# A change to a kernel

A Trainium2 kernel in raw Bass. Each change is traced through the code before it is run; then its result is given, and at the end why.

## The inputs

From the reference program:

~~~python
D_MODEL = 1024
BATCH = 1
SEQ = 512
DEPTH = 2
N_META = 16
CHUNK = 128
Q_BLOCK = 128
CONV_W = 256
CONV_K = 3
RET_HEADS = 4
RET_DK = 64
RET_DV = 64
MLA_HEADS = 8
MLA_NOPE = 64
MLA_ROPE = 32
MLA_V = 64
MLA_QK = MLA_NOPE + MLA_ROPE
Q_LORA = 256
KV_LORA = 128
MIX_OUT = CONV_W + RET_HEADS * RET_DV + MLA_HEADS * MLA_V
D_FF = 4 * D_MODEL
ROPE_BASE = 10000.0
NORM_EPS = 1e-6
IN_SIZES = (CONV_W, CONV_W, CONV_W,
            RET_HEADS * RET_DK, RET_HEADS * RET_DK, RET_HEADS * RET_DV, RET_HEADS * RET_DV,
            Q_LORA, KV_LORA, MLA_ROPE)
D_IN = sum(IN_SIZES)
kernel_name = "hymba_conv_retention_mla_hybrid"
_drawn_inputs = setup_inputs
def setup_inputs(seed: int = 0) -> dict:
    key = jax.random.key(seed)
    ks = jax.random.split(key, 16)
    nrm = jax.random.normal
    def gain(k, shape):
        return 1.0 + 0.02 * nrm(k, shape, jnp.float32)
    return {
        "x": nrm(ks[0], (BATCH, SEQ, D_MODEL), jnp.float32),
        "meta_tokens": nrm(ks[1], (N_META, D_MODEL), jnp.float32),
        "attn_norm_g": gain(ks[2], (DEPTH, D_MODEL)),
        "w_in": nrm(ks[3], (DEPTH, D_MODEL, D_IN), jnp.float32) * D_MODEL ** -0.5,
        "conv_w": nrm(ks[4], (DEPTH, CONV_K, CONV_W), jnp.float32) * CONV_K ** -0.5,
        "ret_gn_g": gain(ks[5], (DEPTH, RET_HEADS, RET_DV)),
        "q_norm_g": gain(ks[6], (DEPTH, Q_LORA)),
        "w_uq": nrm(ks[7], (DEPTH, Q_LORA, MLA_HEADS * MLA_QK), jnp.float32) * Q_LORA ** -0.5,
        "kv_norm_g": gain(ks[8], (DEPTH, KV_LORA)),
        "w_ukv": nrm(ks[9], (DEPTH, KV_LORA, MLA_HEADS * (MLA_NOPE + MLA_V)), jnp.float32) * KV_LORA ** -0.5,
        "q_head_norm_g": gain(ks[10], (DEPTH, MLA_QK)),
        "k_head_norm_g": gain(ks[11], (DEPTH, MLA_QK)),
        "w_out": nrm(ks[12], (DEPTH, MIX_OUT, D_MODEL), jnp.float32) * MIX_OUT ** -0.5,
        "mlp_norm_g": gain(ks[13], (DEPTH, D_MODEL)),
        "w_mlp_in": nrm(ks[14], (DEPTH, D_MODEL, D_FF), jnp.float32) * D_MODEL ** -0.5,
        "w_mlp_out": nrm(ks[15], (DEPTH, D_FF, D_MODEL), jnp.float32) * D_FF ** -0.5,
    }
def setup_inputs(seed=0):
    import zlib
    import numpy as np
    out = dict(_drawn_inputs(seed))
    spreads = {}
    factors = {'ret_gn_g': 7.842,
     'q_norm_g': 8.0,
     'kv_norm_g': 8.0,
     'q_head_norm_g': 8.0,
     'k_head_norm_g': 8.0}
    for name, (base, spread) in spreads.items():
        noise = np.random.default_rng([zlib.crc32(name.encode()), seed]).standard_normal(out[name].shape)
        drawn = base * np.exp(spread * noise) if base else spread * noise
        out[name] = __import__('jax').numpy.asarray(drawn.astype(out[name].dtype))
    for name, factor in factors.items():
        out[name] = (out[name] * factor).astype(out[name].dtype)
    return out
~~~

## The kernel

This version passes the check below. Parts that the changes do not touch are left out, as marked.

~~~python
from contextlib import ExitStack
import concourse.bass as bass
from concourse import mybir
F32 = mybir.dt.float32
F32R = mybir.dt.float32r
BF16 = mybir.dt.bfloat16
ALU = mybir.AluOpType
ACT = mybir.ActivationFunctionType
AX = mybir.AxisListType.X
P = 128
DEPTH, D, SEQ, META = 2, 1024, 512, 16
T = META + SEQ
TH = T // 2
KT = D // P
EPS = 1e-6
CONV_W = 256
RH, RD = 4, 64
NH, NOPE, ROPE, DV = 8, 64, 32, 64
QK = NOPE + ROPE
HG = NH // 2
Q_LORA, KV_LORA = 256, 128
DFF = 4 * D
FG = 1024
NGRP = DFF // FG
NT = 5
OFF_B, OFF_C, OFF_H = 0, 256, 512
OFF_RQ, OFF_RK, OFF_RV, OFF_RG = 768, 1024, 1280, 1536
OFF_CQ, OFF_CKV = 1792, 2048
D_IN = 2208
TA = [(0, META)] + [(META + P * i, P) for i in range(NT - 1)]
TB = [(P * i, min(P, T - P * i)) for i in range(NT)]
N_IN, N_OUT = 18, 8
PRE_TILES = N_IN + N_OUT
GT = 16
L_TILES = PRE_TILES + GT * NGRP
PRE_HALVES = 32
L_HALVES = PRE_HALVES + GT * NGRP
PRE_BLOCKS = PRE_HALVES // 2
L_BLOCKS = L_HALVES // 2
WS = 4
SS = 2
HALVES = ([("T", n) for n in range(6)] + [("U", 0), ("U", 1)] + [("T", 6), ("T", 7)] + [("U", 2), ("U", 3)]
          + [("T", 8), ("T", 9)] + [("U", 4), ("U", 5)] + [("T", n) for n in range(10, PRE_TILES)])
TILE_HALF = {n: i for i, (kind, n) in enumerate(HALVES) if kind == "T"}
MLA_HALF = {n: i for i, (kind, n) in enumerate(HALVES) if kind == "U"}
SLOT = {}
for _n in range(PRE_TILES):
    SLOT[TILE_HALF[_n]] = _n % 4 if _n < 4 or _n >= 18 - 2 else _n % 2
for _n in range(18, PRE_TILES):
    SLOT[TILE_HALF[_n]] = (_n - 18) % 4
SLOT[TILE_HALF[16]], SLOT[TILE_HALF[17]] = 2, 3
for _n in range(6):
    SLOT[MLA_HALF[_n]] = 2 + _n % 2
LOADS = {0: [4], 1: [5], 2: [6], 3: [7], 4: [8], 5: [9], 6: [10, 11, 12], 7: [13], 8: [14, 15, 16], 9: [17],
         10: [18], 11: [19], 12: [20], 13: [21, 22, 23], 14: [24], 15: [25], 16: [26], 17: [27],
         18: [28], 19: [29], 20: [30], 21: [31]}
FREED = {4: ("T", 0), 5: ("T", 1), 6: ("T", 2), 7: ("T", 3), 8: ("T", 4), 9: ("T", 5), 10: ("U", 4), 11: ("U", 4),
         12: ("T", 6), 13: ("T", 7), 14: ("U", 9), 15: ("U", 9), 16: ("T", 8), 17: ("T", 9), 18: ("T", 10),
         19: ("T", 11), 20: ("T", 12), 21: ("T", 13), 22: ("U", 14), 23: ("U", 19), 24: ("T", 14), 25: ("T", 15),
         26: ("T", 16), 27: ("T", 17), 28: ("T", 18), 29: ("T", 19), 30: ("T", 20), 31: ("T", 21)}
GAPS = {5: [], 6: [], 7: [], 8: [], 9: [], 10: [], 11: [], 12: [], 13: []}
_u = 0
_t = 0
for _gap, _cnt in zip(range(5, 14), [3, 2, 3, 2, 3, 2, 3, 2, 0]):
    GAPS[_gap] = [("tr", _t + _i) for _i in range(_u - _t)]
    _t = _u
    GAPS[_gap] += [("u", _u + _i) for _i in range(_cnt)]
    _u += _cnt
AUX_SEQ = [x for g in range(5, 14) for x in GAPS[g]]
AUX_BANK = {x: 4 + i % 4 for i, x in enumerate(AUX_SEQ)}
AUX_PREV = {x: (AUX_SEQ[i - 4] if i >= 4 else None) for i, x in enumerate(AUX_SEQ)}
CONSTS = {}
_c = 0
for _name, _w in (("ident", P), ("perm", P), ("ones", P), ("keep", P), ("rope_c", T), ("rope_s", T),
                  ("tok_c", NT * ROPE), ("tok_s", NT * ROPE), ("g_out", NT * RH), ("g_in", NT * RH),
                  ("eps", 1), ("eps_q", 1)):
    CONSTS[_name] = (_c, _w)
    _c += _w
N_CONST = _c
PARAMS = {}
# ... lines 81 to 85 left out
N_PARAM = _c
NEG = -1e30
def trunk(nc, x, meta, consts, maskneg, params, w_in, w_uq, w_ukv, w_out, w_mlp_in, w_mlp_out, out):
    with ExitStack() as ctx:
        at = [nc.sbuf_base + (-nc.sbuf_base) % 32]
        def own(name, shape, dt=F32):
            size = 4 if dt != BF16 else 2
            for s in shape[1:]:
                size *= s
            off = at[0]
            at[0] += size + (-size) % 32
            return nc.alloc_sbuf_tensor_at(name, shape, dt, offset=off), off
        def over(name, shape, off, dt=F32):
            return nc.alloc_sbuf_tensor_at(name, shape, dt, offset=off)
        def sem(name):
            return ctx.enter_context(nc.semaphore(name))
# ... lines 102 to 105 left out
        yh, yreg = own("yh", [P, KT, T], F32R)
        yl, _ = own("yl", [P, KT, T], F32R)
        stage, _ = own("stage", [P, SS, 2048])
# ... lines 109 to 112 left out
        V, _ = own("V", [P, NT, NH * DV])
# ... lines 114 to 119 left out
        sq0, sqreg = own("sq0", [P, T])
        tmp, tmpreg = own("tmp", [P, T])
        rstd, _ = own("rstd", [P, T])
        gate, _ = own("gate", [P, 2, T])
        raw, _ = own("raw", [P, 2, T])
# ... lines 125 to 138 left out
        cacc = [over("ca0", [P, T], lo + 2 * TB4), over("ca1", [P, T], lo + 3 * TB4)]
# ... lines 140 to 143 left out
        def over_h(name, shape):
            size = 4
            for s in shape[1:]:
                size *= s
            t = over(name, shape, hoff[0])
            hoff[0] += size + (-size) % 32
            assert hoff[0] <= hreg + 2 * KT * TB4
            return t
        SC_OFF = [0, 528, 928, 1200, 1344]
# ... lines 153 to 167 left out
        ps = ctx.enter_context(nc.psum_tensor("ps", [P, 8, 512], F32))
        psf = ps[:, :, :].rearrange("p b c -> p (b c)")
        def C(name, rows=P):
            o, w = CONSTS[name]
            return con[0:rows, o:o + w]
        def PAR(name, i=0, rows=P):
            o, _ = PARAMS[name]
            return par[0:rows, o + i:o + i + 1]
        def pair(b):
            return ps[:, b:b + 2, 0:TH]
        def two(ap):
            return ap.rearrange("p (a b) -> p a b", a=2)
        ident = C("ident")
        lat_sq = [sq0, tmp, acc]
        con_in = sem("con_in")
        settled = sem("settled")
        x_in = sem("x_in")
        par_in = sem("par_in")
        stage_in = [sem(f"stage_in{i}") for i in range(SS)]
        setup = sem("setup")
        w_hi = sem("w_hi")
        w_lo = sem("w_lo")
        t_done = sem("t_done")
        t_read = sem("t_read")
# ... lines 192 to 205 left out
        rq_new, rp_done, rp_read = sem("rq_new"), sem("rp_done"), sem("rp_read")
        rv_tr, rv_read = sem("rv_tr"), sem("rv_read")
        gz_new, gate_new = sem("gz_new"), sem("gate_new")
        yc_new, yc_hi, yc_lo = sem("yc_new"), sem("yc_hi"), sem("yc_lo")
# ... lines 210 to 216 left out
        def settle(eng):
            eng.sem_inc(settled, 1)
        def tile_no(l, n):
            return (l + 1) * L_TILES + n + 1
        def half_no(l, i):
            return l * L_HALVES + i + 1
        W_PRIME = 2
        def grp(l, g, n, per=GT):
            return l * 0 + (l * NGRP + g) * per + n + 1
        block = ctx.enter_context(nc.Block())
        @block.sync
        def _(sp):
# ... lines 229 to 232 left out
            sp.dma_start(xin[:, :, :], x[0].rearrange("(t p) d -> p t d", p=P)).then_inc(x_in, 16)
            def load(l, j, dst, src):
                sp.wait_ge(w_lo, W_PRIME + l * L_HALVES + 2 * (j - 1))
                settle(sp)
                sp.dma_start(dst, src).then_inc(stage_in[j % SS], 16)
            def slab(j, w=256):
                return stage[:, j % SS, 0:KT * w].rearrange("p (k n) -> p k n", k=KT)
            with sp.Fori(0, DEPTH) as l:
                def win(col, w=256):
                    return w_in[l, :, col:col + w].rearrange("(k p) n -> p k n", p=P)
                def uq(c):
                    return w_uq[l, :, c * HG * QK:(c + 1) * HG * QK].rearrange("(k p) n -> p k n", p=P)
                load(l, 0, slab(0), win(OFF_CQ))
                load(l, 1, slab(1, 160), win(OFF_CKV, 160))
                load(l, 2, slab(2), win(OFF_RQ))
                load(l, 3, stage[:, 1, 0:2 * HG * QK].rearrange("p (k n) -> p k n", k=2), uq(0))
                load(l, 4, slab(4), win(OFF_RK))
                load(l, 5, stage[:, 1, 0:2 * HG * QK].rearrange("p (k n) -> p k n", k=2), uq(1))
                load(l, 6, slab(6), win(OFF_RV))
                load(l, 7, stage[:, 1, 0:1024], w_ukv[l])
                for j, col in ((8, OFF_RG), (9, OFF_C), (10, OFF_H), (11, OFF_B)):
                    load(l, j, slab(j), win(col))
                for c in range(4):
                    load(l, 12 + c, slab(12 + c),
                         w_out[l, :, c * 256:(c + 1) * 256].rearrange("(k p) n -> p k n", p=P))
                def group(g):
                    for c in range(4):
                        sp.wait_ge(w_lo, W_PRIME + l * L_HALVES + PRE_HALVES + g * GT + 2 * (c - 1))
                        settle(sp)
                        sp.dma_start(slab(c), w_mlp_in[l, :, bass.ds(g * FG + c * 256, 256)]
                                     .rearrange("(k p) n -> p k n", p=P)).then_inc(stage_in[c % SS], 16)
                    for c in range(4):
                        sp.wait_ge(w_lo, W_PRIME + l * L_HALVES + PRE_HALVES + g * GT + 2 * (c + 3))
                        settle(sp)
                        sp.dma_start(slab(c), w_mlp_out[l, bass.ds(g * FG, FG), c * 256:(c + 1) * 256]
                                     .rearrange("(k p) n -> p k n", p=P)).then_inc(stage_in[c % SS], 16)
                group(0)
# ... lines 270 to 280 left out
        def _(pe):
# ... lines 282 to 293 left out
            def gemm(no, half, slot, rh, rl, ready, cols=P, rows=KT):
                b = 2 * ((no % 2))
                first = True
                for k in range(rows):
                    if ready:
                        ready(k)
                    for w, r in ((wh, rh), (wh, rl), (wl, rh)):
                        for c in range(2):
                            last = mm(ps[:, b + c, 0:TH], w[:, slot, k * P:(k + 1) * P],
                                      r[:, k, c * TH:(c + 1) * TH],
                                      start=(k == 0 and w is wh and r is rh), stop=(k == rows - 1 and w is wl))
                return last
            def tile(l, n, rh, rl, ready=None):
                pe.wait_ge(w_lo, W_PRIME + half_no(l, TILE_HALF[n]))
                pe.wait_ge(t_read, tile_no(l, n - 2))
                gemm(n, TILE_HALF[n], SLOT[TILE_HALF[n]], rh, rl, ready).then_inc(t_done, 1)
            def mean_square(first_bank):
                for c in range(2):
                    last = mm(ps[:, first_bank + c, 0:TH], C("ones"), acc[:, c * TH:(c + 1) * TH],
                              start=True, stop=True)
                last.then_inc(ms_done, 1)
            def group(l, g, kind):
                for m in range(GT):
                    pe.wait_ge(w_lo, W_PRIME + l * L_HALVES + PRE_HALVES + g * GT + m + 1)
                    pe.wait_ge(t_read, (l + 1) * L_TILES + PRE_TILES + g * GT + m - 1)
                    if m < 8:
                        def ready(k):
                            if kind == "first" and m == 0:
                                pe.wait_ge(xm_lo, l * KT + k + 1)
# ... lines 323 to 326 left out
                    else:
                        def ready(k):
                            if m == 8:
                                pe.wait_ge(s_lo, (l * NGRP + g) * 8 + k + 1)
                        gemm(m, None, m % WS, yh, yl, ready).then_inc(t_done, 1)
            with pe.Fori(0, DEPTH) as l:
                def aux_free(item):
                    prev = AUX_PREV[item]
                    if prev is not None:
                        kind, i = prev
                        pe.wait_ge(u_read if kind == "u" else tr_read, l * 20 + i + 1)
                def unit(u):
                    b = AUX_BANK[("u", u)]
                    aux_free(("u", u))
                    c, tt = u // NT % 2, u % NT
                    t0 = TA[tt][0]
                    if u < 10:
                        if u == 0:
                            pe.wait_ge(lat_lo, l * 3 + 2)
                        if tt == 0:
                            pe.wait_ge(w_lo, W_PRIME + half_no(l, MLA_HALF[2 * c + 1]))
                        for k in range(2):
                            s = SLOT[MLA_HALF[2 * c + k]]
                            for a, w in ((ch, wh), (cl, wh), (ch, wl)):
                                last = mm(ps[:, b, 0:HG * QK], a[:, k, t0:t0 + P], w[:, s, 0:HG * QK],
                                          start=(k == 0 and a is ch and w is wh), stop=(k == 1 and w is wl))
                    else:
                        if u == 10:
                            pe.wait_ge(lat_lo, l * 3 + 3)
                        if tt == 0:
                            pe.wait_ge(w_lo, W_PRIME + half_no(l, MLA_HALF[4 + c]))
                        s = SLOT[MLA_HALF[4 + c]]
                        for a, w in ((ch, wh), (cl, wh), (ch, wl)):
                            last = mm(ps[:, b, :], a[:, 2, t0:t0 + P], w[:, s, 0:512],
                                      start=(a is ch and w is wh), stop=(w is wl))
                    last.then_inc(u_done, 1)
                def unit_transpose(u):
                    b = AUX_BANK[("tr", u)]
                    aux_free(("tr", u))
                    R = TA[u % NT][1]
                    pe.wait_ge(u_tok, l * 20 + u + 1)
                    settle(pe)
                    for h in range(HG):
                        last = nc.tensor.transpose(ps[0:QK, b, h * P:h * P + R],
                                                   qn[0:R, u % 3, h * QK:(h + 1) * QK], ident[0:R, 0:R])
                    last.then_inc(tr_done, 1)
                def gap(n):
                    for kind, i in GAPS.get(n, []):
                        (unit if kind == "u" else unit_transpose)(i)
                def swap_halves(i):
                    b = 4 + 2 * (i % 2)
                    pe.wait_ge(rq_new, l * 4 + i + 1)
                    if i >= 2:
                        pe.wait_ge(rp_read, l * 4 + i - 1)
                    for c in range(2):
                        last = mm(ps[:, b + c, 0:TH], C("perm"), rqk[:, i, c * TH:(c + 1) * TH],
                                  start=True, stop=True)
                    last.then_inc(rp_done, 1)
                for n in range(N_IN):
                    def ready(k):
                        if n == 0:
                            pe.wait_ge(xa_lo, l * KT + k + 1)
# ... lines 389 to 406 left out
                        pe.wait_ge(raw_new, l * 4 + 4)
                        settle(pe)
                        for tt, (t0, R) in enumerate(TA):
                            last = nc.tensor.transpose(ps[0:R, 6, tt * ROPE:(tt + 1) * ROPE],
                                                       krT[96:P, t0:t0 + R], ident[96:P, 96:P])
                        last.then_inc(kr_tr, 1)
                        pe.wait_ge(lat_std, l * 2 + 2)
                        pe.wait_ge(kr_read, l + 1)
                    gap(n)
                    if n == 13:
                        pe.wait_ge(tr_read, l * 20 + 20)
                        swap_halves(0)
                        swap_halves(1)
                    if n == 14:
                        swap_halves(2)
                        swap_halves(3)
                    if n == 15:
                        pe.wait_ge(gz_new, l * 4 + 2)
                        pe.wait_ge(rp_read, l * 4 + 4)
                        for it, (t0, R) in enumerate(TB):
                            for f in range(2):
                                o = (it % 2) * 256 + f * P
                                last = nc.tensor.transpose(ps[0:R, 4 + it // 2, o:o + P],
                                                           raw[:, f, t0:t0 + R], ident)
                        last.then_inc(rv_tr, 1)
                def ret_scores(h):
# ... lines 433 to 453 left out
                def ret_sum(h):
                    pe.wait_ge(rs_mask, l * 4 + h + 1)
                    if h == 0:
                        pe.wait_ge(t_read, tile_no(l, N_IN - 1))
                    for it, (i0, R) in enumerate(TB):
                        for jt in range(it + 1):
                            j0, K = TB[jt]
                            o = SC_OFF[jt] + i0 - j0
                            last = mm(ps[0:R, it // 2, (it % 2) * 256 + h * RD:(it % 2) * 256 + (h + 1) * RD],
                                      sc[0:K, h % 2, o:o + R], vtok[0:K, jt, h * RD:(h + 1) * RD],
                                      start=(jt == 0), stop=(jt == it))
                    last.then_inc(ro_done, 1)
# ... lines 466 to 473 left out
                def s_bank(item):
                    return 4 + 2 * (item % 2)
                def item_no(u):
                    return u if u < NH else u + 2
                def scores(u):
                    tt, h = u // NH, u % NH
                    q0, R = TA[tt]
                    L = q0 + R
# ... lines 482 to 501 left out
                def p_transpose(u):
                    tt, h = u // NH, u % NH
                    R = TA[tt][1]
# ... lines 505 to 518 left out
                def p_v(u):
                    tt, h = u // NH, u % NH
                    R = TA[tt][1]
# ... lines 522 to 534 left out
                def y_transpose(tt):
                    R = TA[tt][1]
                    pe.wait_ge(a_o, l * NT + tt + 1)
                    settle(pe)
                    for f in range(4):
                        last = nc.tensor.transpose(ps[:, 2, f * P:f * P + R], yo[0:R, f * P:(f + 1) * P],
                                                   ident[0:R, 0:R])
                    last.then_inc(a_ytr, 1)
# ... lines 543 to 568 left out
                for n in range(N_IN, PRE_TILES):
                    def ready(k):
                        if n == N_IN:
                            if k < 2:
                                pe.wait_ge(yc_lo, l * 2 + k + 1)
                            elif k < 4:
                                pe.wait_ge(yr_lo, l * 2 + k - 1)
                            elif k == 4:
                                pe.wait_ge(ya_lo, l * NT + NT)
# ... lines 578 to 593 left out
        def pt_read(eng, copy, l, u):
            tt = u // NH
            eng.wait_ge(a_tr, l * 40 + u + 1)
            if u - 3 >= NH:
                eng.wait_ge(a_pv, l * 40 + u - 2)
            src, dst = ps[:, u % 2, 0:tt * P], pt[:, u % 3, 0:tt * P]
            if u > NH:
                eng.wait_ge(a_pt, l * 32 + u - 8)
            if copy is None:
                nc.vector.tensor_copy(dst, src).then_inc(a_pt, 1)
            else:
                copy(dst, src, ACT.Copy).then_inc(a_pt, 1)
        def y_hi(act, A, l, tt):
            t0, R = TA[tt]
            act.wait_ge(a_ytr, l * NT + tt + 1)
            A(yh[:, 4:8, t0:t0 + R], ps[:, 2, :].rearrange("p (f t) -> p f t", f=4)[:, :, 0:R],
              ACT.Copy).then_inc(ya_hi, 1)
        @block.scalar
        def _(act):
            A = nc.scalar.activation
            act.wait_ge(con_in, 32)
            act.wait_ge(par_in, 16)
            def x_split(g, k, sem_new, sem_hi, value):
                act.wait_ge(sem_new, value)
                A(hh[:, k, :], xT[:, k, :], ACT.Copy, scale=PAR(g, k)).then_inc(sem_hi, 1)
            for k in range(KT):
                x_split("attn_g", k, xa_new, xa_hi, k + 1)
            def source(i):
                st = stage[:, (i // 2) % SS, :]
                h = i % 2
                if HALVES[i] == ("T", 2):
                    return st[:, 0:KT * 160].rearrange("p (k n) -> p k n", k=KT)[:, :, 0:P], KT
                if HALVES[i] == ("T", 3):
                    return st[:, 0:KT * 160].rearrange("p (k n) -> p k n", k=KT)[:, :, 32:160], KT
                if HALVES[i][0] == "T":
                    return st.rearrange("p (k n) -> p k n", k=KT)[:, :, h * P:(h + 1) * P], KT
                w = HG * QK if HALVES[i][1] < 4 else 512
                return st[:, h * w:(h + 1) * w], w
            def hi(l, i):
# ... lines 633 to 638 left out
                else:
# ... lines 640 to 642 left out
                    else:
                        act.wait_ge(u_done, l * 20 + n + 1)
                A(dst, src, ACT.Copy).then_inc(w_hi, 1)
            def mlp_hi(l, g, m, freed):
                j = m // 2
                act.wait_ge(stage_in[j % SS], 16 * (l * (L_BLOCKS // 2) + PRE_BLOCKS // 2 + g * 4 + j // 2 + 1))
                act.wait_ge(t_done, freed)
                A(wh[:, m % WS, :].rearrange("p (k n) -> p k n", k=KT),
                  stage[:, j % SS, :].rearrange("p (k n) -> p k n", k=KT)[:, :, (m % 2) * P:(m % 2 + 1) * P],
                  ACT.Copy).then_inc(w_hi, 1)
            def root(value):
                act.wait_ge(ms_done, value)
                A(two(tmp[:, :]), pair(4), ACT.Sqrt, bias=C("eps"), scale=1.0 / D).then_inc(std_new, 1)
            def group(l, g, kind):
                for m in range(GT):
# ... lines 658 to 662 left out
                    if m < 8:
                        act.wait_ge(s_new, (l * NGRP + g) * 8 + m + 1)
                        A(yh[:, m, :], ts[:, m % 2, :], ACT.Copy).then_inc(s_hi, 1)
                    elif kind == "last":
                        if m == 8:
                            act.wait_ge(par_in, 16 * (l + 2))
                        x_split("attn_g", m - 8, xa_new, xa_hi, (l + 1) * KT + m - 7)
            with act.Fori(0, DEPTH) as l:
                def unit(u):
                    b = AUX_BANK[("u", u)]
                    c, tt = u // NT % 2, u % NT
                    R = TA[tt][1]
                    s = [sq0, sq1][u % 2]
                    if u == 0:
                        act.wait_ge(kr_ss, l + 1)
                    act.wait_ge(u_done, l * 20 + u + 1)
                    if u >= 10:
                        A(V[0:R, tt, c * HG * DV:(c + 1) * HG * DV].rearrange("p (h d) -> p h d", h=HG),
                          ps[0:R, b, :].rearrange("p (h d) -> p h d", h=HG)[:, :, NOPE:], ACT.Copy)
                    if u >= 2:
                        act.wait_ge(u_ss, l * 20 + u - 1)
                    if u < 10:
                        A(s[0:R, 0:HG * QK], ps[0:R, b, 0:HG * QK], ACT.Square).then_inc(u_sq, 1)
                    else:
                        A(s[0:R, 0:HG * NOPE].rearrange("p (h d) -> p h d", h=HG),
                          ps[0:R, b, :].rearrange("p (h d) -> p h d", h=HG)[:, :, 0:NOPE],
                          ACT.Square).then_inc(u_sq, 1)
                def unit_root(u):
                    tt = u % NT
                    R = TA[tt][1]
                    act.wait_ge(u_ss, l * 20 + u + 1)
                    if u < 10:
                        A(ust[0:R, u, :], uss[0:R, u % 3, :], ACT.Sqrt, bias=C("eps_q", R),
                          scale=1.0).then_inc(u_std, 1)
                    else:
                        A(ust[0:R, u, :], uss[0:R, u % 3, :], ACT.Sqrt, bias=small[0:R, 8 + tt:9 + tt],
                          scale=1.0 / QK).then_inc(u_std, 1)
                def unit_read(u):
                    b = AUX_BANK[("tr", u)]
                    c, tt = u // NT % 2, u % NT
                    t0, R = TA[tt]
                    act.wait_ge(tr_done, l * 20 + u + 1)
                    dst, g = (qT, "qh_g") if u < 10 else (kT, "kh_g")
                    A(dst[0:QK, c * HG:(c + 1) * HG, t0:t0 + R],
                      ps[0:QK, b, :].rearrange("p (h t) -> p h t", h=HG)[:, :, 0:R], ACT.Copy,
                      scale=PAR(g, 0, QK)).then_inc(tr_read, 1)
                for i in range(4):
                    hi(l, i)
                for n in range(N_IN):
# ... lines 712 to 719 left out
                    if n == 4:
# ... lines 721 to 723 left out
                        for k in range(3):
                            act.wait_ge(lat_new, l * 3 + k + 1)
                            A(ch[:, k, :], [raw[:, 0, :], raw[:, 1, :], ckv[:, :]][k], ACT.Copy).then_inc(lat_hi, 1)
                    items = GAPS.get(n, [])
                    for kind, i in items:
                        if kind == "tr":
                            unit_read(i)
                    us = [i for kind, i in items if kind == "u"]
                    for i in us[:2]:
                        unit(i)
                    for j, i in enumerate(us):
                        unit_root(i)
                        if j == 0 and len(us) == 3:
                            unit(us[2])
                    if n in (16, 17):
                        act.wait_ge(yc_new, l * 2 + n - 15)
                        A(yh[:, n - 16, :], [raw[:, 0, :], raw[:, 1, :]][n - 16], ACT.Copy).then_inc(yc_hi, 1)
                    if n == 14:
                        for f in range(2):
                            act.wait_ge(gz_new, l * 4 + 3 + f)
                            A(gate[:, f, :], gate[:, f, :], ACT.Silu).then_inc(gate_new, 1)
                    for i in LOADS[n]:
                        hi(l, i)
                for h in range(RH):
                    if h >= 2:
                        act.wait_ge(ro_done, l * 4 + h - 1)
                    act.wait_ge(rs_done, l * 12 + 3 * h + 1)
                    A(two(sc[:, h % 2, 0:T]), pair(4), ACT.Copy).then_inc(rs_read, 1)
                    act.wait_ge(rs_done, l * 12 + 3 * h + 2)
                    A(sc[:, h % 2, T:T + 400], ps[:, 6, 0:400], ACT.Copy).then_inc(rs_read, 1)
                    act.wait_ge(rs_done, l * 12 + 3 * h + 3)
                    A(sc[:, h % 2, 928:928 + 416], ps[:, 7, 0:416], ACT.Copy).then_inc(rs_read, 1)
                    A(sc[0:META, h % 2, 1344:1360], ps[0:META, 7, 416:432], ACT.Copy).then_inc(rs_read, 1)
                act.wait_ge(ro_ss, l + 1)
                A(small[:, 32:52], small[:, 52:72], ACT.Sqrt, bias=C("eps"), scale=1.0 / RD).then_inc(ro_std, 1)
                for u in range(40):
                    tt, h = u // NH, u % NH
                    q0, R = TA[tt]
                    L = q0 + R
# ... lines 763 to 771 left out
                    if u == 9:
                        for f in range(2):
                            act.wait_ge(yr_new, l * 2 + f + 1)
                            A(yh[:, 2 + f, :], gate[:, f, :], ACT.Copy).then_inc(yr_hi, 1)
                    if h == 3 and tt:
                        y_hi(act, A, l, tt - 1)
# ... lines 778 to 790 left out
            for i in range(1, 8, 2):
                act.wait_ge(fin_tr, i + 1)
                t, f = i // 2, i % 2
                act.wait_ge(fin_read, i)
                A(xout[:, t, f * 512:(f + 1) * 512], ps[:, i % 4, :], ACT.Copy).then_inc(fin_read, 1)
        @block.vector
        def _(dve):
            TT = nc.vector.tensor_tensor
            TS = nc.vector.tensor_scalar
            STT = nc.vector.scalar_tensor_tensor
# ... lines 801 to 809 left out
            def x_low(g, k, sem_hi, sem_lo, value):
                dve.wait_ge(sem_hi, value)
                STT(hl[:, k, :], xT[:, k, :], PAR(g, k), hh[:, k, :].bitcast(F32), ALU.mult,
                    ALU.subtract).then_inc(sem_lo, 1)
            for k in range(KT):
                b = 2 * (k % 2)
# ... lines 816 to 823 left out
            def source(i):
                st = stage[:, (i // 2) % SS, :]
                h = i % 2
                if HALVES[i] == ("T", 2):
                    return st[:, 0:KT * 160].rearrange("p (k n) -> p k n", k=KT)[:, :, 0:P], KT
                if HALVES[i] == ("T", 3):
                    return st[:, 0:KT * 160].rearrange("p (k n) -> p k n", k=KT)[:, :, 32:160], KT
                if HALVES[i][0] == "T":
                    return st.rearrange("p (k n) -> p k n", k=KT)[:, :, h * P:(h + 1) * P], KT
                w = HG * QK if HALVES[i][1] < 4 else 512
                return st[:, h * w:(h + 1) * w], w
            def low(l, i):
                dve.wait_ge(w_hi, half_no(l, i))
                src, n = source(i)
                s = SLOT[i]
                if n == KT:
                    h, o = (w[:, s, :].rearrange("p (k n) -> p k n", k=KT) for w in (wh, wl))
                else:
                    h, o = (w[:, s, 0:n] for w in (wh, wl))
                TT(o, src, h.bitcast(F32), ALU.subtract).then_inc(w_lo, 1)
            def mlp_low(l, g, m):
                dve.wait_ge(w_hi, l * L_HALVES + PRE_HALVES + g * GT + m + 1)
                h, o = (w[:, m % WS, :].rearrange("p (k n) -> p k n", k=KT) for w in (wh, wl))
                src = stage[:, (m // 2) % SS, :].rearrange("p (k n) -> p k n", k=KT)
                TT(o, src[:, :, (m % 2) * P:(m % 2 + 1) * P], h.bitcast(F32), ALU.subtract).then_inc(w_lo, 1)
            def invert(value):
                dve.wait_ge(std_new, value)
                nc.vector.reciprocal(rstd[:, :], tmp[:, :])
                drain()
            def x_add(k, no, value, done):
                dve.wait_ge(t_done, value)
                TT(two(xT[:, k, :]), pair(2 * (no % 2)), two(xT[:, k, :]), ALU.add).then_inc(t_read, 1)
                drain()
                if done is not None:
                    dve.sem_inc(done, 1)
            def group(l, g, kind):
                for m in range(GT):
# ... lines 861 to 873 left out
                    if m < 8:
                        dve.wait_ge(s_hi, (l * NGRP + g) * 8 + m + 1)
                        TT(yl[:, m, :], ts[:, m % 2, :], yh[:, m, :].bitcast(F32), ALU.subtract).then_inc(s_lo, 1)
                    elif kind == "last":
                        if m == 8:
                            dve.wait_ge(par_in, 16 * (l + 2))
                        x_low("attn_g", m - 8, xa_hi, xa_lo, (l + 1) * KT + m - 7)
            with dve.Fori(0, DEPTH) as l:
                def unit_sum(u):
                    R = TA[u % NT][1]
                    w = QK if u < 10 else NOPE
                    dve.wait_ge(u_sq, l * 20 + u + 1)
                    if u >= 3:
                        dve.wait_ge(u_std, l * 20 + u - 2)
                    nc.vector.tensor_reduce(
                        uss[0:R, u % 3, :], [sq0, sq1][u % 2][0:R, 0:HG * w].rearrange("p (h d) -> p h d", h=HG),
                        AX, ALU.add).then_inc(u_ss, 1)
                def unit_norm(u):
                    b = AUX_BANK[("u", u)]
                    tt = u % NT
                    R = TA[tt][1]
                    dve.wait_ge(u_std, l * 20 + u + 1)
                    nc.vector.reciprocal(ust[0:R, u, :], ust[0:R, u, :])
                    drain()
                    if u >= 3:
                        dve.wait_ge(tr_done, l * 20 + u - 2)
                    o = qn[0:R, u % 3, :].rearrange("p (h d) -> p h d", h=HG)
                    r = ust[0:R, u, :].unsqueeze(2)
                    if u < 10:
                        TT(o, ps[0:R, b, 0:HG * QK].rearrange("p (h d) -> p h d", h=HG),
                           r.broadcast_to([R, HG, QK]), ALU.mult).then_inc(u_read, 1)
                        drain()
                        HR = ROPE // 2
                        tc, tsn = (rt[0:R, i, :].rearrange("p (h d) -> p h d", h=HG) for i in range(2))
                        def tab(i, a, c):
                            return tabs[0:R, i, tt, a:c].unsqueeze(1).broadcast_to([R, HG, c - a])
                        TT(tc, o[:, :, NOPE:QK], tab(0, 0, ROPE), ALU.mult)
                        TT(tsn[:, :, 0:HR], o[:, :, NOPE + HR:QK], tab(1, 0, HR), ALU.mult)
                        TT(tsn[:, :, HR:ROPE], o[:, :, NOPE:NOPE + HR], tab(1, HR, ROPE), ALU.mult)
                        drain()
                        TT(o[:, :, NOPE:QK], tc, tsn, ALU.add).then_inc(u_tok, 1)
                    else:
                        TT(o[:, :, 0:NOPE], ps[0:R, b, :].rearrange("p (h d) -> p h d", h=HG)[:, :, 0:NOPE],
                           r.broadcast_to([R, HG, NOPE]), ALU.mult).then_inc(u_read, 1)
                        TT(o[:, :, NOPE:QK], krg[0:R, tt, :].unsqueeze(1).broadcast_to([R, HG, ROPE]),
                           r.broadcast_to([R, HG, ROPE]), ALU.mult)
                        drain()
                        dve.sem_inc(u_tok, 1)
                def scaled(n, dst, rows=slice(0, P)):
                    dve.wait_ge(t_done, tile_no(l, n))
                    b = 2 * (n % 2)
                    return TT(two(dst), ps[rows, b:b + 2, 0:TH], two(rstd[rows, :]), ALU.mult)
                def freed():
                    drain()
                    dve.sem_inc(t_read, 1)
                def rope_tables():
                    for i, (g, t) in enumerate((("qrope_g", "tok_c"), ("qrope_g", "tok_s"), ("krope_g", "tok_c"),
# ... lines 931 to 936 left out
                        else:
                            HR = ROPE // 2
# ... lines 939 to 946 left out
                for n in range(N_IN):
                    if n < 2:
                        scaled(n, raw[:, n, :])
                    elif n == 2:
                        scaled(n, ckv[:, :])
                    elif n == 3:
                        scaled(n, krT[96:P, :], slice(96, P))
                    elif n < 8:
                        scaled(n, rqk[:, n - 4, :])
                    elif n < 10:
                        scaled(n, raw[:, n - 8, :])
                    elif n < 12:
                        scaled(n, gate[:, n - 10, :])
                    elif n < 14:
                        scaled(n, cu[n - 12][:, :])
                    elif n < 16:
                        scaled(n, sq0[:, :])
                    else:
                        scaled(n, raw[:, n - 16, :])
                    freed()
                    if n < 4:
                        dve.sem_inc(raw_new, 1)
                    if 4 <= n < 8:
                        dve.sem_inc(rq_new, 1)
                    if 8 <= n < 12:
                        dve.sem_inc(gz_new, 1)
                    if n in (14, 15):
                        f = n - 14
                        TT(cu[f][:, :], cu[f][:, :], sq0[:, :], ALU.mult)
                        drain()
                        TS(cacc[f][:, :], cu[f][:, :], PAR("conv", 3 * f + 2), None, ALU.mult)
                        drain()
                        STT(cacc[f][:, 1:T], cu[f][:, 0:T - 1], PAR("conv", 3 * f + 1), cacc[f][:, 1:T],
                            ALU.mult, ALU.add)
                        drain()
                        STT(cacc[f][:, 2:T], cu[f][:, 0:T - 2], PAR("conv", 3 * f), cacc[f][:, 2:T],
                            ALU.mult, ALU.add)
                    if n == 4:
# ... lines 985 to 992 left out
                        for k in range(3):
                            dve.wait_ge(lat_hi, l * 3 + k + 1)
                            TT(cl[:, k, :], [raw[:, 0, :], raw[:, 1, :], ckv[:, :]][k], ch[:, k, :].bitcast(F32),
                               ALU.subtract).then_inc(lat_lo, 1)
                    if n == 5:
                        nc.vector.memset(kr[:, 0, :], 0.0)
# ... lines 999 to 1004 left out
                        HR = ROPE // 2
                        t1 = sq0[:, 0:NT * ROPE].rearrange("p (t d) -> p t d", t=NT)
                        t2 = tmp[:, 0:NT * ROPE].rearrange("p (t d) -> p t d", t=NT)
                        TT(t2, kr[:, :, :], kr[:, :, :], ALU.mult)
                        TT(krg[:, :, :], kr[:, :, :], tabs[:, 2, :, :], ALU.mult)
# ... lines 1010 to 1014 left out
                        drain()
                        TS(small[:, 8:8 + NT], small[:, 8:8 + NT], 1.0 / QK, EPS, ALU.mult, ALU.add)
                        drain()
                        dve.sem_inc(kr_ss, 1)
                    us = [i for kind, i in GAPS.get(n, []) if kind == "u"]
                    for i in us:
                        unit_sum(i)
                    for i in us:
                        unit_norm(i)
                    for i in {13: (0, 1), 14: (2, 3)}.get(n, ()):
                        dve.wait_ge(rp_done, l * 4 + i + 1)
                        TT(two(sq0[:, :]), pair(4 + 2 * (i % 2)), two(C("rope_s")), ALU.mult)
                        TT(rqk[:, i, :], rqk[:, i, :], C("rope_c"), ALU.mult)
                        drain()
                        TT(rqk[:, i, :], rqk[:, i, :], sq0[:, :], ALU.add)
                        drain()
                        dve.sem_inc(rp_read, 1)
                    if n == 15:
                        dve.wait_ge(rv_tr, l + 1)
                        for it, (t0, R) in enumerate(TB):
                            o = (it % 2) * 256
                            gi = CONSTS["g_in"][0] + it * RH
                            TT(vtok[0:R, it, :].rearrange("p (h d) -> p h d", h=RH),
                               ps[0:R, 4 + it // 2, o:o + 256].rearrange("p (h d) -> p h d", h=RH),
                               con[0:R, gi:gi + RH].unsqueeze(2).broadcast_to([R, RH, RD]), ALU.mult)
                        drain()
                        dve.sem_inc(rv_read, 1)
                    if n >= 16:
                        f = n - 16
                        TT(raw[:, f, :], raw[:, f, :], cacc[f][:, :], ALU.mult).then_inc(yc_new, 1)
                    for i in LOADS[n]:
                        low(l, i)
                    if n >= 16:
                        dve.wait_ge(yc_hi, l * 2 + f + 1)
                        TT(yl[:, f, :], raw[:, f, :], yh[:, f, :].bitcast(F32), ALU.subtract).then_inc(yc_lo, 1)
                for h in range(RH):
                    dve.wait_ge(rs_read, l * 16 + 4 * h + 4)
                    for j, (t0, R) in enumerate(TB):
                        o = SC_OFF[j]
                        last = TT(sc[0:R, h % 2, o:o + R], sc[0:R, h % 2, o:o + R], C("keep", R)[:, 0:R], ALU.mult)
                    drain()
                    dve.sem_inc(rs_mask, 1)
                dve.wait_ge(ro_done, l * 4 + 4)
                for it, (t0, R) in enumerate(TB):
# ... lines 1059 to 1071 left out
                def biggest(u):
                    tt = u // NH
                    q0, R = TA[tt]
                    it = u if u < NH else u + 2
                    b = 4 + 2 * (it % 2)
                    dve.wait_ge(a_s, l * 40 + u + 1)
                    nc.vector.tensor_reduce(nmax[0:R, u:u + 1], psf[0:R, b * 512:b * 512 + q0 + R], AX, ALU.max,
                                            negate=True).then_inc(a_max, 1)
                def ptm_read(u):
                    R = TA[u // NH][1]
                    dve.wait_ge(a_tr, l * 40 + u + 1)
                    if u >= 2:
                        dve.wait_ge(a_pv, l * 40 + u - 1)
                    copy(ptm[0:META, u % 2, 0:R], ps[0:META, 2, 0:R]).then_inc(a_ptm, 1)
                def normalised(tt):
                    R = TA[tt][1]
                    dve.wait_ge(a_pv, l * 40 + tt * NH + NH)
                    nc.vector.reciprocal(esum[0:R, tt * NH:(tt + 1) * NH], esum[0:R, tt * NH:(tt + 1) * NH])
                    drain()
                    if tt:
                        dve.wait_ge(a_ytr, l * NT + tt)
                    TT(yo[0:R, :].rearrange("p (h d) -> p h d", h=NH),
                       ps[0:R, 3, :].rearrange("p (h d) -> p h d", h=NH),
                       esum[0:R, tt * NH:(tt + 1) * NH].unsqueeze(2).broadcast_to([R, NH, DV]),
                       ALU.mult).then_inc(a_o, 1)
                def y_low(tt):
                    t0, R = TA[tt]
                    dve.wait_ge(ya_hi, l * NT + tt + 1)
                    TT(yl[:, 4:8, t0:t0 + R], ps[:, 2, :].rearrange("p (f t) -> p f t", f=4)[:, :, 0:R],
                       yh[:, 4:8, t0:t0 + R].bitcast(F32), ALU.subtract).then_inc(ya_lo, 1)
                for u in range(41):
                    if u < 40:
# ... lines 1104 to 1126 left out
                    if u == 12:
                        for f in range(2):
                            dve.wait_ge(yr_hi, l * 2 + f + 1)
                            TT(yl[:, 2 + f, :], gate[:, f, :], yh[:, 2 + f, :].bitcast(F32),
                               ALU.subtract).then_inc(yr_lo, 1)
                    if u % NH == 1 and u > NH:
                        normalised(u // NH - 1)
# ... lines 1134 to 1179 left out
    def put(name, a):
        o, w = CONSTS[name]
        c[:, o:o + w] = a
# ... lines 1183 to 1187 left out
    def angles(dim):
        inv = f(1.0) / (f(10000.0) ** (np.arange(0, dim, 2, dtype=f) / f(dim)))
        ang = np.arange(T, dtype=f)[:, None] * inv[None, :]
        return np.cos(ang).astype(f), np.sin(ang).astype(f)
# ... lines 1192 to 1210 left out
def kernel(x, meta_tokens, attn_norm_g, w_in, conv_w, ret_gn_g, q_norm_g, w_uq, kv_norm_g, w_ukv,
# ... lines 1212 to 1217 left out
    def put(name, a):
        o, w = PARAMS[name]
        par[:DEPTH, :a.shape[1], o:o + w] = a
# ... lines 1221 to 1235 left out
    args = [nc.dram_tensor(n, a.shape, mybir.dt.from_np(a.dtype), kind="ExternalInput").ap()
            for n, a in arrays.items()]
    out = nc.dram_tensor("out_dram", (1, SEQ, D), F32, kind="ExternalOutput").ap()
# ... lines 1239 to 1241 left out
~~~

## The check

Each version is built for the chip and then run in the instruction-level simulator with its race detector on. The run must end, and the outputs must be finite and agree with the reference within bounds. A version can fail by a data race, a semaphore race, a deadlock, NaN or inf, wrong values, a read of memory that it has not written, or a refusal by the build. The simulator fills memory that was never written with NaN and refuses most reads of bytes that still belong to an earlier tile.

## Change 1, to the kernel above

~~~diff
--- before.py
+++ after.py
@@ -39,8 +39,8 @@
 L_BLOCKS = L_HALVES // 2
 WS = 4
 SS = 2
-HALVES = ([("T", n) for n in range(6)] + [("U", 0), ("U", 1)] + [("T", 6), ("T", 7)] + [("U", 2), ("U", 3)]
-          + [("T", 8), ("T", 9)] + [("U", 4), ("U", 5)] + [("T", n) for n in range(10, PRE_TILES)])
+HALVES = ([("T", n) for n in range(6)] + [("U", 0), ("U", 1)] + [("T", n) for n in range(6, 10)] + [("U", 2), ("U", 3)]
+          + [("T", 10), ("T", 11)] + [("U", 4), ("U", 5)] + [("T", n) for n in range(12, PRE_TILES)])
 TILE_HALF = {n: i for i, (kind, n) in enumerate(HALVES) if kind == "T"}
 MLA_HALF = {n: i for i, (kind, n) in enumerate(HALVES) if kind == "U"}
 SLOT = {}
@@ -51,22 +51,22 @@
 SLOT[TILE_HALF[16]], SLOT[TILE_HALF[17]] = 2, 3
 for _n in range(6):
     SLOT[MLA_HALF[_n]] = 2 + _n % 2
-LOADS = {0: [4], 1: [5], 2: [6], 3: [7], 4: [8], 5: [9], 6: [10, 11, 12], 7: [13], 8: [14, 15, 16], 9: [17],
+LOADS = {0: [4], 1: [5], 2: [6], 3: [7], 4: [8], 5: [9], 6: [10], 7: [11, 12, 13], 8: [14], 9: [15, 16, 17],
          10: [18], 11: [19], 12: [20], 13: [21, 22, 23], 14: [24], 15: [25], 16: [26], 17: [27],
          18: [28], 19: [29], 20: [30], 21: [31]}
-FREED = {4: ("T", 0), 5: ("T", 1), 6: ("T", 2), 7: ("T", 3), 8: ("T", 4), 9: ("T", 5), 10: ("U", 4), 11: ("U", 4),
-         12: ("T", 6), 13: ("T", 7), 14: ("U", 9), 15: ("U", 9), 16: ("T", 8), 17: ("T", 9), 18: ("T", 10),
+FREED = {4: ("T", 0), 5: ("T", 1), 6: ("T", 2), 7: ("T", 3), 8: ("T", 4), 9: ("T", 5), 10: ("T", 6), 11: ("T", 7),
+         12: ("U", 4), 13: ("U", 4), 14: ("T", 8), 15: ("T", 9), 16: ("U", 9), 17: ("U", 9), 18: ("T", 10),
          19: ("T", 11), 20: ("T", 12), 21: ("T", 13), 22: ("U", 14), 23: ("U", 19), 24: ("T", 14), 25: ("T", 15),
          26: ("T", 16), 27: ("T", 17), 28: ("T", 18), 29: ("T", 19), 30: ("T", 20), 31: ("T", 21)}
-GAPS = {5: [], 6: [], 7: [], 8: [], 9: [], 10: [], 11: [], 12: [], 13: []}
+GAPS = {n: [] for n in range(6, 15)}
 _u = 0
 _t = 0
-for _gap, _cnt in zip(range(5, 14), [3, 2, 3, 2, 3, 2, 3, 2, 0]):
+for _gap, _cnt in zip(range(6, 15), [3, 2, 3, 2, 3, 2, 3, 2, 0]):
     GAPS[_gap] = [("tr", _t + _i) for _i in range(_u - _t)]
     _t = _u
     GAPS[_gap] += [("u", _u + _i) for _i in range(_cnt)]
     _u += _cnt
-AUX_SEQ = [x for g in range(5, 14) for x in GAPS[g]]
+AUX_SEQ = [x for g in range(6, 15) for x in GAPS[g]]
 AUX_BANK = {x: 4 + i % 4 for i, x in enumerate(AUX_SEQ)}
 AUX_PREV = {x: (AUX_SEQ[i - 4] if i >= 4 else None) for i, x in enumerate(AUX_SEQ)}
 CONSTS = {}
@@ -179,6 +179,7 @@
             return ap.rearrange("p (a b) -> p a b", a=2)
         ident = C("ident")
         lat_sq = [sq0, tmp, acc]
+        btile = [sq0, tmp]
         con_in = sem("con_in")
         settled = sem("settled")
         x_in = sem("x_in")
@@ -247,10 +248,11 @@
                 load(l, 2, slab(2), win(OFF_RQ))
                 load(l, 3, stage[:, 1, 0:2 * HG * QK].rearrange("p (k n) -> p k n", k=2), uq(0))
                 load(l, 4, slab(4), win(OFF_RK))
-                load(l, 5, stage[:, 1, 0:2 * HG * QK].rearrange("p (k n) -> p k n", k=2), uq(1))
-                load(l, 6, slab(6), win(OFF_RV))
-                load(l, 7, stage[:, 1, 0:1024], w_ukv[l])
-                for j, col in ((8, OFF_RG), (9, OFF_C), (10, OFF_H), (11, OFF_B)):
+                load(l, 5, slab(5), win(OFF_RV))
+                load(l, 6, stage[:, 0, 0:2 * HG * QK].rearrange("p (k n) -> p k n", k=2), uq(1))
+                load(l, 7, slab(7), win(OFF_RG))
+                load(l, 8, stage[:, 0, 0:1024], w_ukv[l])
+                for j, col in ((9, OFF_C), (10, OFF_H), (11, OFF_B)):
                     load(l, j, slab(j), win(col))
                 for c in range(4):
                     load(l, 12 + c, slab(12 + c),
@@ -413,14 +415,14 @@
                         pe.wait_ge(lat_std, l * 2 + 2)
                         pe.wait_ge(kr_read, l + 1)
                     gap(n)
-                    if n == 13:
+                    if n == 14:
                         pe.wait_ge(tr_read, l * 20 + 20)
                         swap_halves(0)
                         swap_halves(1)
-                    if n == 14:
+                    if n == 15:
                         swap_halves(2)
                         swap_halves(3)
-                    if n == 15:
+                    if n == 16:
                         pe.wait_ge(gz_new, l * 4 + 2)
                         pe.wait_ge(rp_read, l * 4 + 4)
                         for it, (t0, R) in enumerate(TB):
@@ -737,8 +739,8 @@
                             unit(us[2])
                     if n in (16, 17):
                         act.wait_ge(yc_new, l * 2 + n - 15)
-                        A(yh[:, n - 16, :], [raw[:, 0, :], raw[:, 1, :]][n - 16], ACT.Copy).then_inc(yc_hi, 1)
-                    if n == 14:
+                        A(yh[:, n - 16, :], btile[n - 16][:, :], ACT.Copy).then_inc(yc_hi, 1)
+                    if n == 15:
                         for f in range(2):
                             act.wait_ge(gz_new, l * 4 + 3 + f)
                             A(gate[:, f, :], gate[:, f, :], ACT.Silu).then_inc(gate_new, 1)
@@ -962,7 +964,7 @@
                     elif n < 16:
                         scaled(n, sq0[:, :])
                     else:
-                        scaled(n, raw[:, n - 16, :])
+                        scaled(n, btile[n - 16][:, :])
                     freed()
                     if n < 4:
                         dve.sem_inc(raw_new, 1)
@@ -1021,7 +1023,7 @@
                         unit_sum(i)
                     for i in us:
                         unit_norm(i)
-                    for i in {13: (0, 1), 14: (2, 3)}.get(n, ()):
+                    for i in {14: (0, 1), 15: (2, 3)}.get(n, ()):
                         dve.wait_ge(rp_done, l * 4 + i + 1)
                         TT(two(sq0[:, :]), pair(4 + 2 * (i % 2)), two(C("rope_s")), ALU.mult)
                         TT(rqk[:, i, :], rqk[:, i, :], C("rope_c"), ALU.mult)
@@ -1029,7 +1031,7 @@
                         TT(rqk[:, i, :], rqk[:, i, :], sq0[:, :], ALU.add)
                         drain()
                         dve.sem_inc(rp_read, 1)
-                    if n == 15:
+                    if n == 16:
                         dve.wait_ge(rv_tr, l + 1)
                         for it, (t0, R) in enumerate(TB):
                             o = (it % 2) * 256
@@ -1041,12 +1043,12 @@
                         dve.sem_inc(rv_read, 1)
                     if n >= 16:
                         f = n - 16
-                        TT(raw[:, f, :], raw[:, f, :], cacc[f][:, :], ALU.mult).then_inc(yc_new, 1)
+                        TT(btile[f][:, :], btile[f][:, :], cacc[f][:, :], ALU.mult).then_inc(yc_new, 1)
                     for i in LOADS[n]:
                         low(l, i)
                     if n >= 16:
                         dve.wait_ge(yc_hi, l * 2 + f + 1)
-                        TT(yl[:, f, :], raw[:, f, :], yh[:, f, :].bitcast(F32), ALU.subtract).then_inc(yc_lo, 1)
+                        TT(yl[:, f, :], btile[f][:, :], yh[:, f, :].bitcast(F32), ALU.subtract).then_inc(yc_lo, 1)
                 for h in range(RH):
                     dve.wait_ge(rs_read, l * 16 + 4 * h + 4)
                     for j, (t0, R) in enumerate(TB):
~~~

### Trace

1. Hunks in order.
 - `HALVES`: T8 and T9 move ahead of U2 and U3; U4 and U5 move behind T10 and T11. Touches `wh`/`wl` slots and stage indices.
 - `LOADS`, `FREED`: when each half is split, and which reader frees its slot.
 - `GAPS`, `AUX_SEQ`: units and transposes move from gaps 5–13 to 6–14, in banks 4–7.
 - `btile = [sq0, tmp]`: new alias.
 - Sync loads 5–8 reordered.
 - PE: `swap_halves` to n = 14 and 15; the value transposes to n = 16.
 - Scalar: Silu to n = 15; `yh` copy from `btile`.
 - Vector: tiles 16 and 17 go to `btile`; swap and value reads one step later; the product and `yl` use `btile`.

2. Does each half still meet its own weights? New indices: 0–5 T0–T5, 6–7 U0–U1, 8–11 T6–T9, 12–13 U2–U3, 14–15 T10–T11, 16–17 U4–U5, 18 on T12 upward. Load j carries halves 2j and 2j+1. Load 4 is RK (T6, T7). Load 5 is `slab(5), win(OFF_RV)` (T8, T9, which go to `raw`). Load 6 is `uq(1)` in stage 0, and 6 % 2 = 0 (U2, U3). Load 7 is RG (T10, T11, which go to `gate`). Load 8 is `w_ukv` in stage 0 (U4, U5). `source(i)` uses `(i // 2) % SS` and picks width 384 or 512 by kind, so it follows. All match.

3. Is any weight slot overwritten while still read? T4–T15 alternate slots 0 and 1; U halves use 2 and 3.
 - 10 (T8, slot 0) waits T6; 11 waits T7.
 - 12 and 13 (U2, U3) replace U0 and U1, last read by unit 4: `("U", 4)`.
 - 14 and 15 (T10, T11) wait T8 and T9.
 - 16 and 17 (U4, U5) replace U2 and U3, last read by unit 9: `("U", 9)`.
 - 18 (T12) waits T10; 20 (T14) waits T12.
 - 22 (T16, slot 2) waits unit 14 and 23 (T17, slot 3) waits unit 19, the last readers of U4 and U5.
 Every entry names the last reader. The body of `hi` is partly left out; its printed branch is `act.wait_ge(u_done, l * 20 + n + 1)`.

4. Can the later loads deadlock? The units per gap are 6: 0–2, 7: 3–4, 8: 5–7, 9: 8–9, 10: 10–12, 11: 13–14, 12: 15–17, 13: 18–19, and 14 holds transposes only.
 - Trip 6 loads half 10 after T6.
 - Trip 7 loads 11, 12, 13; units 3 and 4 belong to gap 7, which PE runs after tile 7, needing nothing later.
 - Unit 5 in gap 8 needs half 13: loaded in trip 7. Tile 8 needs half 10 and tile 9 needs half 11: both ready.
 - Trip 8 loads 14 and trip 9 loads 15, 16, 17 after unit 9 in gap 9. Tile 10 needs 14, unit 10 needs 16, tile 11 needs 15, unit 15 needs 17.
 - Trip 13 loads 21–23 after unit 19 in gap 13; tile 14 needs 20 from trip 12; tile 16 needs 22.
 Sync waits `W_PRIME + l * L_HALVES + 2 * (j - 1)`: load 7 waits for halves through 11, done in trip 7, and half 14 is wanted in trip 8. No cycle arises.

5. Do the auxiliary banks collide? The item order is unchanged, so `AUX_BANK` and `AUX_PREV` keep their values; `aux_free` waits for the item four back. In gap 7 the PE transposes units 0–2 and then runs 3 and 4; Vector's `unit_norm(3)` waits for one transpose, already issued ahead. Before unit 0 the PE still passes `kr_read` and `lat_std`, which sat before the older gap. At n = 14 `tr_read, l * 20 + 20` precedes the swaps; Scalar issues `unit_read` for 18 and 19 at the start of trip 14's items. The banks are therefore free.

6. Do the moved swaps and transposes still pair up? Swaps 0 and 1 occur at 14 on both engines, 2 and 3 at 15; swap 2 waits `rp_read` of swap 0, given in Vector trip 14. At n = 16 PE waits `rp_read, l * 4 + 4`, given in trip 15, then transposes `raw` into banks 4–6. Vector waits `rv_tr` in trip 16 after `scaled(16)`, and PE's order is tile 16 and then the transposes. Tile 17 needs only `t_read` of tile 15. No cycle. The body of `ret_scores`, where `rv_read` may be awaited, is left out.

7. Why must tile 16 leave `raw`? `scaled(16)` runs before Vector waits for `rv_tr`, so a write to `raw[:, 0, :]` would meet the transposes. The new target is `sq0`, and no `raw` write remains after tile 9 in the layer. Closed by `scaled(n, btile[n - 16][:, :])`.

8. Is `sq0` free at tile 16? Scalar's last write is unit 18 in gap 13; `unit_sum(18)` reads it on Vector in trip 13, before `scaled(14, sq0)`. Trip 15 uses it for tile 15, whose product into `cu` is drained, then for swaps 2 and 3, each ending in `drain()`. Tile 16 then writes it, and `freed()` drains before the product. The Trainium skill's VectorE page warns that the engine's own drain does not make a same-engine read-after-write safe; here the explicit `drain()` stands between. Scalar copies after `yc_new`; Vector reads again only after `yc_hi`, which implies that the product completed. No later `sq0` write in the printed loop precedes that read.

9. Is `tmp` free at tile 17? `root` writes it and `invert` reads it before tiles; the squares are Scalar work, and the `t2` use at n = 5 is Vector work that ends at `kr_ss`. Nothing printed writes `tmp` between then and tile 17. The next `root` is in the MLP, behind PE work that needs `yc_lo`. Regions `sqreg` and `tmpreg` may have overlays whose lines are left out. Among printed Scalar work after trip 17, the `sc` copies precede attention; whether anything shares these bytes cannot be formed.

10. Do longer lives of other buffers hurt? `ch` and `cl` are read by PE until unit 19 in gap 13, one trip later than before. `cu[1]` is written in trip 13 and `cacc` in 14 and 15, at `lo` offsets; the definition of `lo` is left out, so no overlap is shown. `yh[:, 0, :]` is written at n = 16, after unit 19. `qn` is read until gap 14, with no printed later writer in the layer. `gate` is complete at n = 11, and Silu at 15 waits `gz_new, l * 4 + 3 + f`, which is met.

11. Legality: `sq0` and `tmp` are `[P, T]` float32 in SBUF, the same slice shape as `raw[:, f, :]`, all starting at partition 0. `yh` is still written through Scalar's Copy, and no new allocation is made.

12. Weighing: no fault follows from the printed lines. The riskiest new access is tile 16's write to `sq0` right after the swaps use it; the `drain()` before `dve.sem_inc(rp_read, 1)` closes it, and `yc_hi` guards the last read. The remaining doubt is unseen overlays (steps 9 and 10). The forecast is that the version passes.

Verdict before the run: it passes the check (chance of passing: 85 in 100).

### Result

The version passed the check.

## Why change 1 passed

A near version failed with a data race:

~~~text
RaceCondition: Single-core race (core 0)
WRITE(raw_70) without proper synchronization with prior op READ(raw_70) which is PE instruction #1048, but this WRITE is only synchronized with PE instructions through #1047.
Prior Instruction I-1875 :  PE Matmult wait:S[rp_read]>=R[PE_tmp_943] out=[dt.float32@ps_set+2048:[[4096, 128], [1, 128]]] in=[dt.float32@con_60_set:[[1930, 128], [1, 128]], dt.float32@raw_70_set:[[1056, 128], [1, 128]]] start_tensor_calc=True stop_tensor_calc=True is_transpose=True tile_size=(128, 128) tile_position=(0, 0) 
[cut]
~~~

From that version to this one:

~~~diff
--- before.py
+++ after.py
@@ -180,4 +180,5 @@
         ident = C("ident")
         lat_sq = [sq0, tmp, acc]
+        btile = [sq0, tmp]
         con_in = sem("con_in")
         settled = sem("settled")
@@ -739,5 +740,5 @@
                     if n in (16, 17):
                         act.wait_ge(yc_new, l * 2 + n - 15)
-                        A(yh[:, n - 16, :], [raw[:, 0, :], raw[:, 1, :]][n - 16], ACT.Copy).then_inc(yc_hi, 1)
+                        A(yh[:, n - 16, :], btile[n - 16][:, :], ACT.Copy).then_inc(yc_hi, 1)
                     if n == 15:
                         for f in range(2):
@@ -964,5 +965,5 @@
                         scaled(n, sq0[:, :])
                     else:
-                        scaled(n, raw[:, n - 16, :])
+                        scaled(n, btile[n - 16][:, :])
                     freed()
                     if n < 4:
@@ -1043,10 +1044,10 @@
                     if n >= 16:
                         f = n - 16
-                        TT(raw[:, f, :], raw[:, f, :], cacc[f][:, :], ALU.mult).then_inc(yc_new, 1)
+                        TT(btile[f][:, :], btile[f][:, :], cacc[f][:, :], ALU.mult).then_inc(yc_new, 1)
                     for i in LOADS[n]:
                         low(l, i)
                     if n >= 16:
                         dve.wait_ge(yc_hi, l * 2 + f + 1)
-                        TT(yl[:, f, :], raw[:, f, :], yh[:, f, :].bitcast(F32), ALU.subtract).then_inc(yc_lo, 1)
+                        TT(yl[:, f, :], btile[f][:, :], yh[:, f, :].bitcast(F32), ALU.subtract).then_inc(yc_lo, 1)
                 for h in range(RH):
                     dve.wait_ge(rs_read, l * 16 + 4 * h + 4)
~~~

The easiest place to break was tile 16's output. PE transposes `raw[:, f, t0:t0 + R]` for the values, and change 1 moves that block from `n == 15` to `n == 16`, after tile 16's matmuls on PE's queue. Vector's `scaled(16, ...)` waits only for tile 16's `t_done`; its wait `dve.wait_ge(rv_tr, l + 1)` comes later in the same trip. So nothing orders that write after the transposes. `scaled(n, btile[n - 16][:, :])` keeps it right: tile 16 lands in `sq0`, and no printed write touches `raw` after tile 9 in the layer.

The near version still had `scaled(n, raw[:, n - 16, :])`. Its message names a WRITE to `raw_70` synchronized with PE only through #1047, against a READ by #1048, a transpose waiting on `rp_read`. The write is not printed; it is likely `scaled(16)`, since tile 17's write follows the `rv_tr` wait. The rule that two engines need a wait between conflicting accesses comes from the message and the Trainium skill's architecture page.

In the original kernel Vector waited for `rv_tr` in trip 15, before tile 16 was written. The new home is free: swaps 2 and 3 finish with `sq0` at a `drain()` before tile 16, and `yc_hi` precedes the last read.

The trace in hindsight. The forecast was right. Step 7 decided it, naming the very write the near version raced on; step 8 closed the new buffer. A false step: step 6 says "Tile 17 needs only `t_read` of tile 15"; `tile` also waits `w_lo` for half 23, loaded in trip 13, so the absence of a cycle stands. Step 9 on `squares` and on where `root` is next called, and the overlay doubts of steps 9 and 10, rested on left-out lines. So did step 8's trust in `drain()`, whose body is not printed. The result settles in the simulator that no overlay or early `tmp` use conflicts, and that the reordered loads neither deadlock nor mismatch. On a chip: not run.

To carry over. When a block that reads a buffer moves one trip later on one engine, check whether the other engine's next write to that buffer comes before any wait of its own that covers the moved block; if so, the write needs such a wait or another buffer that is free by then.
